# A change to a kernel

A Trainium2 kernel in raw Bass. Each change is traced through the code before it is run; then its result is given, and at the end why.

## The inputs

From the reference program:

~~~python
D_MODEL = 1024
BATCH = 1
SEQ = 512
DEPTH = 2
D_MIX = D_MODEL
D_FF = 4 * D_MODEL
NORM_EPS = 1e-5
SHORT_CONV = 4
ATT_HEAD_DIM = 64
ATT_Q_HEADS = (D_MIX // 2) // ATT_HEAD_DIM
ATT_KV_HEADS = ATT_Q_HEADS // 4
ATT_WINDOW = 128
ROPE_THETA = 500000.0
ROPE_DIM = ATT_HEAD_DIM // 4
ML_HEADS = 4
ML_V_DIM = (D_MIX // 2) // ML_HEADS
ML_QK_DIM = ML_V_DIM // 2
ML_CHUNK = 128
ML_NORM_EPS = 1e-6
SSM_HEAD_DIM = 64
SSM_HEADS = (D_MIX // 2) // SSM_HEAD_DIM
SSM_GROUPS = 2
SSM_STATE = 128
SSM_CHUNK = 128
RW_HEAD_DIM = 64
RW_HEADS = (D_MIX // 2) // RW_HEAD_DIM
RW_DECAY_LORA = 64
RW_AAA_LORA = 64
RW_GATE_LORA = 128
RW_LN_EPS = 64e-5
N_EVEN = (DEPTH + 1) // 2
N_ODD = DEPTH // 2
ATT_Q_W = ATT_Q_HEADS * ATT_HEAD_DIM
ATT_KV_W = ATT_KV_HEADS * ATT_HEAD_DIM
ML_QK_W = ML_HEADS * ML_QK_DIM
ML_V_W = ML_HEADS * ML_V_DIM
EVEN_IN = ATT_Q_W + 2 * ATT_KV_W + 2 * ML_QK_W + 2 * ML_V_W + 2 * ML_HEADS
EVEN_OUT = ATT_Q_W + ML_V_W
SSM_INNER = SSM_HEADS * SSM_HEAD_DIM
~~~

The reference program's inputs, by name, type and shape:

~~~text
x: float32 [1, 512, 1024]
mix_norm: float32 [2, 1024]
mlp_norm: float32 [2, 1024]
w_up: float32 [2, 1024, 4096]
w_down: float32 [2, 4096, 1024]
e_w_in: float32 [1, 1024, 2312]
e_w_out: float32 [1, 1024, 1024]
att_sinks: float32 [1, 8]
ml_conv_w: float32 [1, 4, 512]
ml_conv_b: float32 [1, 512]
ml_i_bias: float32 [1, 4]
ml_f_bias: float32 [1, 4]
ml_norm: float32 [1, 512]
o_w_in: float32 [1, 1024, 3336]
o_w_out: float32 [1, 1024, 1024]
ssm_conv_w: float32 [1, 4, 1024]
ssm_conv_b: float32 [1, 1024]
ssm_dt_bias: float32 [1, 8]
ssm_a_log: float32 [1, 8]
ssm_d: float32 [1, 8]
ssm_norm: float32 [1, 512]
rw_mu: float32 [1, 1792]
rw_w0: float32 [1, 512]
rw_w2: float32 [1, 64, 512]
rw_a0: float32 [1, 512]
rw_a2: float32 [1, 64, 512]
rw_g2: float32 [1, 128, 512]
rw_k_k: float32 [1, 512]
rw_k_a: float32 [1, 512]
rw_r_k: float32 [1, 8, 64]
rw_ln_w: float32 [1, 512]
rw_ln_b: float32 [1, 512]
final_norm: float32 [1024]
~~~

## The kernel

This version passes the check below. Parts that the changes do not touch are left out, as marked.

~~~python
from contextlib import ExitStack
import numpy as np
import concourse.bass as bass
from concourse import mybir
F32 = mybir.dt.float32
F32R = mybir.dt.float32r
ALU = mybir.AluOpType
ACT = mybir.ActivationFunctionType
AX = mybir.AxisListType
P = 128
T = 512
NT = T // P
D = 1024
KT = D // P
FF = 4096
FT = FF // P
SW = P
RING = 4
CUT = 2
NBANK = 8
BANK = 512
NEG = -1.0e30
HUGE = 1.0e38
DECAY_K = float(np.exp(np.float32(-0.5)))
SUB = 32
LEVEL_SIZES = (32, 64)
LEVELS = len(LEVEL_SIZES)
# ... lines 28 to 71 left out
def _offsets(cols):
    at, out = 0, {}
    for name, a in cols:
        out[name] = (at, a.shape[1])
        at += a.shape[1]
    return out, at
MAIN_COLS, EVEN_COLS = _const_columns()
MAIN_AT, MAIN_W = _offsets(MAIN_COLS)
EVEN_AT, EVEN_W = _offsets(EVEN_COLS)
STACK_A = [("mix_norm", 16), ("mlp_norm", 16), ("final_norm", 8), ("ml_conv_w", 16), ("ml_conv_b", 4),
           ("ssm_conv_w", 32), ("ssm_conv_b", 8)]
STACK_B = [("rw_mu", 14), ("rw_w0", 4), ("rw_a0", 4), ("rw_k_k", 4), ("rw_k_a", 4), ("rw_r_k", 4)]
ROWS = [("att_sinks", 8), ("ml_i_bias", 4), ("ml_f_bias", 4), ("ssm_dt_bias", 8), ("ssm_a_log", 8), ("ssm_d", 8),
        ("ml_norm", 512), ("ssm_norm", 512), ("rw_ln_w", 512), ("rw_ln_b", 512)]
def _starts(spec):
    at, out = 0, {}
    for name, n in spec:
        out[name] = at
        at += n
    return out, at
A_AT, A_N = _starts(STACK_A)
B_AT, B_N = _starts(STACK_B)
R_AT, R_N = _starts(ROWS)
E_GATES, E_Q, E_K, E_VA, E_QK, E_V, E_O = 2304, 0, 512, 640, 768, 1280, 1792
GATE_SLOT = E_GATES + 8 - P
EVEN_SLOTS = ([(GATE_SLOT, ("f", "gates"))] + [(E_QK + P * j, ("qk", j)) for j in range(4)]
              + [(E_K, ("k",)), (E_VA, ("f", "v_att"))] + [(E_Q + P * j, ("q", j)) for j in range(4)]
              + [(E_V + P * j, ("f", "v", j)) for j in range(4)] + [(E_O + P * j, ("f", "o", j)) for j in range(4)])
O_Z, O_XBC, O_DT, O_RW = 0, 512, 1536, 1544
RW_ORDER = [12, 13] + list(range(4, 8)) + list(range(4)) + list(range(8, 12))
ODD_SLOTS = ([(O_DT, ("f", "dt"))] + [(O_XBC + P * j, ("xbc", j)) for j in range(8)]
# ... lines 103 to 149 left out
    after = {14: ("ssd_front", 0), 16: ("ssd_back", 0), 17: ("ssd_front", 1), 19: ("ssd_back", 1),
             20: ("ssd_front", 2), 22: ("ssd_back", 2), 23: ("ssd_front", 3), 25: ("ssd_back", 3)}
# ... lines 152 to 161 left out
STAGE_AT = 13056
ARENA = STAGE_AT + 2 * P
class Plan:
    def __init__(self):
        self.turns = [0] * NBANK
        self.at = {}
        self.next = 0
    def put(self, *key, bank=None, times=1):
        if bank is None:
            bank = self.next
            self.next = (self.next + 1) % NBANK
        assert key not in self.at, key
        self.at[key] = (bank, self.turns[bank])
        self.turns[bank] += times
def make_plan():
    plan = Plan()
    put = plan.put
# ... lines 179 to 182 left out
    for layer in range(2):
# ... lines 184 to 218 left out
        else:
# ... lines 220 to 227 left out
                elif kind == "ssd_front":
                    n = item[1]
                    put("x_tok", n)
                    put("b_tok", n)
                    put("a_row", n, 0)
                    put("a_row", n, 1)
                    put("cb", n)
                else:
                    n = item[1]
                    put("y_diag", n)
                    if n:
                        put("y_off", n)
                    if n < NT - 1:
                        put("s_loc", n)
            put("kk_sum")
            for f in range(4):
                put("y_ssm", f)
            for f in range(4):
                put("decay", f)
                put("a", f)
                put("kk_inv", f)
            for n in range(NT):
                put("g_tok", n)
            for n in range(NT):
                put("rv_tok", n)
            for n in range(NT):
                for par in range(2):
                    put("sub", n, par)
            put("bonus")
            for n in range(NT):
                put("rk_tok", n)
                put("rb_tok", n)
                for f in range(4):
                    for par in range(2):
                        put("mats", n, f, par)
                for level in range(LEVELS):
# ... lines 264 to 286 left out
def trunk(nc, dram, out):
    PLAN = make_plan()
    with ExitStack() as ctx:
        def sb(name, width):
            return ctx.enter_context(nc.sbuf_tensor(name, [P, width], F32))
        def sem(name):
            return ctx.enter_context(nc.semaphore(name))
        def cut(tile, at, *shape):
            n = int(np.prod(shape))
            v = tile[:, at:at + n]
            if len(shape) == 2:
                v = v.rearrange("p (a b) -> p a b", b=shape[1])
            if len(shape) == 3:
                v = v.rearrange("p (a b c) -> p a b c", b=shape[1], c=shape[2])
            return v
        ps = ctx.enter_context(nc.psum_tensor("ps", [P, NBANK, BANK], F32))
        h_t = sb("h", KT * T)
        y_t = sb("y_mix", KT * T)
        raw_w = sb("raw_w", RING * KT * SW)[:, :].rearrange("p (r k c) -> p r k c", r=RING, c=SW)
        def sbr(stack, name, width):
            return stack.enter_context(nc.sbuf_tensor(name, [P, width], F32R))
# ... lines 308 to 321 left out
        arena = sb("arena", ARENA)
        rms_t = sb("rms", T)[:, :]
# ... lines 324 to 326 left out
        y_mix = cut(y_t, 0, KT, T)
        def const(name):
            at, w = MAIN_AT[name]
            return main_t[:, at:at + w]
        ident, ones, upper, blocks = const("ident"), const("ones"), const("upper"), const("blocks")
        eps = const("eps")
        def col_a(name, i):
            return cols_t[:, A_AT[name] + i:A_AT[name] + i + 1]
        def col_b(name, i):
            return cols_t[:, A_N + B_AT[name] + i:A_N + B_AT[name] + i + 1]
        def row(name, width):
            return rows_t[:, R_AT[name]:R_AT[name] + width]
        def over(ap, axis, n):
            v = ap.unsqueeze(axis)
            shape = list(v.shape)
            shape[axis] = n
            return v.to_broadcast(shape)
# ... lines 344 to 353 left out
        lora_in = sem("lora_in")
# ... lines 355 to 365 left out
        def bank(key):
            return ps[:, PLAN.at[key][0], :]
        def free(eng, *key):
            b, turn = PLAN.at[key]
            if turn:
                eng.wait_ge(bank_free[b], turn)
            return ps[:, b, :]
        def full(eng, *key):
            b, turn = PLAN.at[key]
            eng.wait_ge(bank_full[b], turn + 1)
            return ps[:, b, :]
        def drained(eng, *key):
            b, turn = PLAN.at[key]
            eng.wait_ge(bank_free[b], turn + 1)
        def full_sem(*key):
            return bank_full[PLAN.at[key][0]]
        def free_sem(*key):
            return bank_free[PLAN.at[key][0]]
# ... lines 384 to 402 left out
        def take(*shape):
            at = pos[0]
            pos[0] += int(np.prod(shape))
            assert pos[0] <= STAGE_AT, pos[0]
            return cut(arena, at, *shape)
        even_t = take(EVEN_W)
        def even_const(name):
            at, w = EVEN_AT[name]
            return even_t[:, at:at + w]
# ... lines 412 to 422 left out
        o_gate = take(NT, 512)
        att_p = [cut(rwkv_raw, 0, 4, 256), cut(rwkv_raw, 1024, 4, 256),
                 relu_t.rearrange("p a t -> p (a t)").rearrange("p (j k) -> p j k", k=256)]
        att_pt = y_mix[:, 4:, :].rearrange("p (a b) t -> p a b t", a=2)
        k_w = cut(arena, conv_at, NT, 256)
        w_ml = cut(late, 0, 4, 4, P)
        k_keep = cut(rwkv_raw, 0, 2, 512)
        dg = cut(arena, conv_at + 1024, 2, 4 * P)
        mtmp = cut(rwkv_raw, 3072, 2, 4 * P)
        qkw = cut(rwkv_raw, 2048, 2, 4 * P)
        n_sb = cut(rwkv_raw, 4096, 2, 2, 129 * 2)
        c_state = cut(rwkv_raw, 4096 + 1032, NT, 2, 129)
        c_tmp = cut(rwkv_raw, 4096 + 1032 + 1032, 2, 129)
        sm_at = [0]
        def tiny(*shape):
            at = sm_at[0]
            sm_at[0] += int(np.prod(shape))
            assert sm_at[0] <= 640
            return cut(small, at, *shape)
        a_mx, a_nm, a_se, a_rs, a_es, a_l = (tiny(3, 4) for _ in range(6))
        gt = tiny(NT, 8)
        fg, af, lf, li, gg, gmax, cmx, mx, marr, mm, dfa, dfb, wi_arg, em_arg = (tiny(NT, 4) for _ in range(14))
# ... lines 445 to 448 left out
        mv = tiny(16, 2)
        raw = cut(rwkv_raw, 0, 14, T + 1)
        pos[0] = 0
        z_tok = take(NT, 512)
# ... lines 453 to 457 left out
        s_state = take(2, 512)
        xdt, xds, s_w, s_t = (cut(arena, xbc_at + j * 1024, 2, 512) for j in range(4))
        s_dg = s_t
        s_m = cut(y_t, 0, 2, 8 * P)
        s_y = y_mix[:, 4:, :]
        pos[0] = 0
        kk_s, b_s, v_tok, g_tok = (cut(late, j * 2048, 4, T) for j in range(4))
        t1, _ = take(T), take(T)
        inv_at = pos[0]
        inv_d = take(8, P)
        inv_t = take(8, P)
        inv_p = take(8, P)
        cum_now, cum_before, cum_exp = (cut(arena, inv_at + j * 2 * T, 2, T) for j in range(3))
        y_rw = take(NT, 512)
        mats_at = pos[0]
        mats = take(8, 4, P)
        mats_rk = cut(arena, mats_at, 4, T)
        decay_s = cut(arena, mats_at + 4 * T, 4, T)
        a_s = cut(y_t, 2048, 4, T)
        k_gain = y_rw
        sums_at = pos[0]
        s_sum = take(512)
        rhs_sb = take(512)
        neg_u = take(512)
        s_rw = take(2, 512)
        sub_tok, sub_prob = (cut(arena, sums_at + j * SUB * SUB, SUB, SUB) for j in range(2))
        sub_tmp = cut(arena, sums_at + 2 * SUB * SUB, 512)
        sub_inv = cut(arena, inv_at, SUB, SUB)
        inv_rows, inv_cols = (cut(rwkv_raw, 8 * (T + 1) + j * SUB * SUB, SUB, SUB) for j in range(2))
        k_tok, bb_tok = (cut(y_t, 2048 + j * 1024, 2, 512) for j in range(2))
        wa2 = lora[:, 0:512]
        g2 = lora[:, 512:1024]
        sm_at[0] = 0
        dtr, dta, dte, dtt, dA = (tiny(NT, 8) for _ in range(5))
        acum = tiny(2, 32)
        nacum, dsx, ea, ds_, dec = (tiny(32) for _ in range(5))
        expa = tiny(8)
        gss = tiny(8)
        bon = tiny(NT, 8)
        e_s = tiny(4, NT)
        e_a = tiny(4, NT)
# ... lines 499 to 501 left out
        names = ("att_max att_exp att_probs halo rope_done kd_v v_ones conv_ready silu_done soft_e soft_l lf_ready "
                 "g_diag g_ready m_diag m_ready wl_ready mexp k_scaled qkw_ready c_ready n_keep hm_done ln_root "
                 "o_sig y_ml_ready ssm_conv ssm_silu s_soft_e s_soft_l da_ready acum_args acum_exps s_diag s_masked "
                 "s_decay s_m_ready xdt_ready s_new xs_kept s_yprod z_silu s_sq s_root y_ssm_ready mixed tanh_done "
                 "gd_sig sgm a_sig cum_args cum_exps kk_sq kk_root rk_ready scales_arg scales tilde mats_ready "
                 "inv_step urhs_ready s_rw_ready ln2_sq ln2_var ln2_root y_rw_ready x_out kkraw inv_zero inv_filled omka_ready k_gained kk_inverted tilde_kr").split()
        S = {n: sem(n) for n in names}
        block = ctx.enter_context(nc.Block())
        @block.sync
        def _(sp):
            sp.dma_start(x_tok_in, dram["x"][0].rearrange("(n p) d -> p n d", p=P)).then_inc(x_in, 16)
            def load(n, src):
                if n >= RING:
                    sp.wait_ge(w_cut, n - RING + 1)
                sp.dma_start(raw_w[:, n % RING], src).then_inc(w_full[n % RING], 16)
# ... lines 517 to 531 left out
            for t in range(NT):
                sp.wait_ge(S["x_out"], 2 * (t + 1))
                sp.dma_start(out[0, t * P:(t + 1) * P, :], arena[:, t * D:(t + 1) * D]).then_inc(out_done, 16)
            sp.wait_ge(out_done, 16 * NT)
        @block.gpsimd
        def _(pool):
            pool.dma_start(main_t[:, :], dram["main_const"]).then_inc(main_in, 16)
            n_stack = 0
            nc.gpsimd.memset(arena[:, STAGE_AT:STAGE_AT + 2 * P], 0.0).then_inc(stack_zero, 1)
            pool.wait_ge(stack_zero, 1)
            stage = {"a": (arena[:, STAGE_AT:STAGE_AT + P], STACK_A, A_AT), "b": (arena[:, STAGE_AT + P:STAGE_AT + 2 * P], STACK_B, B_AT)}
# ... lines 543 to 552 left out
            for name, n in ROWS:
                pool.dma_start(row(name, n), dram[name][0:1, :].to_broadcast([P, n])).then_inc(rows_in, 16)
            pool.dma_start(wa2[0:64, :], dram["rw_w2"][0]).then_inc(lora_in, 16)
            pool.dma_start(wa2[64:128, :], dram["rw_a2"][0]).then_inc(lora_in, 16)
            pool.dma_start(g2, dram["rw_g2"][0]).then_inc(lora_in, 16)
            def low_part(n):
                nc.gpsimd.tensor_tensor(w_lo[:, n % CUT], raw_w[:, n % RING], w_hi[:, n % CUT].bitcast(F32), ALU.subtract).then_inc(w_cut, 1)
# ... lines 560 to 575 left out
        N_STACK = len(STACK_A) + len(STACK_B)
        stage_a, stage_b = arena[:, STAGE_AT:STAGE_AT + P], arena[:, STAGE_AT + P:STAGE_AT + 2 * P]
        @block.tensor
        def _(pe):
            mm = nc.tensor.matmul
            def close(ins, *key):
                ins.then_inc(full_sem(*key), 1)
            def turn(key, parts):
                o = free(pe, *key)
                for j, src in enumerate(parts):
                    ins = nc.tensor.transpose(o[:, j * P:(j + 1) * P], src, ident)
                close(ins, *key)
            def norm(i):
                o = free(pe, "norm", i)
                pe.wait_ge(summed, KT * (i + 1))
                close(mm(o, ones, rms_t, start=True, stop=True), "norm", i)
            def products(pairs):
                for k in range(KT):
                    o, (a_hi, a_lo), (b_hi, b_lo) = pairs(k)
                    mm(o, a_hi, b_hi, start=(k == 0), stop=False)
                    mm(o, a_hi, b_lo, start=False, stop=False)
                    ins = mm(o, a_lo, b_hi, start=False, stop=(k == KT - 1))
                return ins
            def feature_tile(o, slot, hi, lo, before=None):
                def pairs(k):
                    if before:
                        before(k)
                    return o, (w_hi[:, slot, k, :], w_lo[:, slot, k, :]), (hi[:, k, :], lo[:, k, :])
                return products(pairs)
            def operand_ready(phase):
                return lambda k: pe.wait_ge(normed, KT * phase + k + 1)
            def project_in(layer, j):
                n = base["in", layer] + j
                key = (EVEN_SLOTS if layer == 0 else ODD_SLOTS)[j][1]
                pe.wait_ge(w_cut, n + 1)
                close(feature_tile(free(pe, *key), n % CUT, hn_hi, hn_lo,
                                   before=operand_ready(3 * layer) if j == 0 else None), *key)
            def turn_projected(layer, key, buf):
                drained(pe, "f", *key)
                turn(key, [f_tile[layer][:, buf, t * P:(t + 1) * P] for t in range(NT)])
            def project_out(layer):
                for j in range(KT):
                    n = base["out", layer] + j
                    pe.wait_ge(w_cut, n + 1)
                    close(feature_tile(free(pe, "out", layer, j), n % CUT, hid_hi, hid_lo,
                                       before=operand_ready(3 * layer + 1) if j == 0 else None), "out", layer, j)
# ... lines 622 to 731 left out
            def odd():
# ... lines 733 to 774 left out
                                ins = mm(o[:, c], xbc[:, 6 + g, tok], s_state[:, n % 2, c], start=True, stop=True)
                            close(ins, "y_off", n)
                        if n < NT - 1:
                            drained(pe, "b_tok", n)
                            o = free(pe, "s_loc", n)
                            for g in range(2):
                                c = slice(g * 256, g * 256 + 256)
                                ins = mm(o[:, c], b_tok[:, n % 2, g * P:(g + 1) * P], xds[:, n % 2, c],
                                         start=True, stop=True)
                            close(ins, "s_loc", n)
                o = free(pe, "kk_sum")
                for f in range(4):
                    pe.wait_ge(S["kk_sq"], f + 1)
                    ins = mm(o[0:8, :], const("to_head")[:, 8 * f:8 * f + 8], b_s[:, f, :], start=(f == 0), stop=(f == 3))
                close(ins, "kk_sum")
                pe.wait_ge(S["y_ssm_ready"], 1)
                for f in range(4):
                    turn(("y_ssm", f), [s_y[:, n, f * P:(f + 1) * P] for n in range(NT)])
                pe.wait_ge(S["tanh_done"], 1)
                pe.wait_ge(lora_in, 48)
                for f in range(4):
                    close(mm(free(pe, "decay", f), wa2[0:64, f * P:(f + 1) * P], raw[0:64, 12, 1:], start=True, stop=True),
                          "decay", f)
                    close(mm(free(pe, "a", f), wa2[64:128, f * P:(f + 1) * P], raw[64:128, 12, 1:], start=True, stop=True),
                          "a", f)
                    pe.wait_ge(S["kk_inverted"], 1)
                    close(mm(free(pe, "kk_inv", f), const("from_head")[0:8, f * P:(f + 1) * P], rms_t[0:8, :],
                             start=True, stop=True), "kk_inv", f)
                pe.wait_ge(S["gd_sig"], 1)
                for n in range(NT):
                    close(mm(free(pe, "g_tok", n), raw[:, 13, 1 + n * P:1 + (n + 1) * P], g2, start=True, stop=True),
                          "g_tok", n)
                for n in range(NT):
                    turn(("rv_tok", n), [raw[:, 8 + f, 1 + n * P:1 + (n + 1) * P] for f in range(4)])
                sub = {(n, par): free(pe, "sub", n, par) for n in range(NT) for par in range(2)}
                for f in range(4):
                    pe.wait_ge(S["tilde"], f + 1)
                    pe.wait_ge(S["tilde_kr"], f + 1)
                    for (n, par), o in sub.items():
                        r, tok = slice(64 * par, 64 * par + 64), slice(n * P, (n + 1) * P)
                        ins = mm(o[:, f * P:(f + 1) * P], kk_s[r, f, tok], b_s[r, f, tok], start=True, stop=True)
                        if f == 3:
                            close(ins, "sub", n, par)
                pe.wait_ge(S["rk_ready"], 4)
                o = free(pe, "bonus")
                heads = const("heads")
                for n in range(NT):
                    for f in range(4):
# ... lines 823 to 825 left out
                for n in range(NT):
                    tok = slice(n * P, (n + 1) * P)
                    rtok = slice(1 + n * P, 1 + (n + 1) * P)
                    turn(("rk_tok", n), [raw[:, 4 + f, rtok] for f in range(4)])
                    turn(("rb_tok", n), [b_s[:, f, tok] for f in range(4)])
                    for f in range(4):
                        for par in range(2):
                            r = slice(64 * par, 64 * par + 64)
                            o = free(pe, "mats", n, f, par)
                            mm(o[:, 0:P], kk_s[r, f, tok], b_s[r, f, tok], start=True, stop=True)
                            mm(o[:, P:2 * P], raw[r, 4 + f, rtok], kk_s[r, f, tok], start=True, stop=True)
                            mm(o[:, 2 * P:3 * P], raw[r, 4 + f, rtok], raw[r, f, rtok], start=True, stop=True)
                            close(mm(o[:, 3 * P:4 * P], b_s[r, f, tok], raw[r, f, rtok], start=True, stop=True),
                                  "mats", n, f, par)
                    for f in range(4):
# ... lines 841 to 938 left out
        def _(act):
            steps = [0]
            A = nc.scalar.activation
            def link(ins):
                steps[0] += 1
                ins.then_inc(act_step, 1)
                act.wait_ge(act_step, steps[0])
            def drain(dst, *key, src=None, scale=1.0):
                o = full(act, *key)
                A(dst, o if src is None else src, ACT.Copy, scale=scale).then_inc(free_sem(*key), 1)
            next_slot = [0]
            def high_part(n):
                A(w_hi[:, n % CUT], raw_w[:, n % RING], ACT.Copy).then_inc(w_high, 1)
            def cut_next():
                n = next_slot[0]
                if n == n_slots:
                    return
                next_slot[0] += 1
                act.wait_ge(w_full[n % RING], 16 * (n // RING + 1))
                if n >= CUT:
                    b, turn = slot_use[n - CUT]
                    act.wait_ge(bank_full[b], turn + 1)
                    act.wait_ge(w_cut, n - CUT + 1)
                high_part(n)
            def square(i, k):
                n = KT * i + k
                if k >= 2:
                    act.wait_ge(summed, n - 1)
                A(relu_t[:, k % 2, :], h[:, k, :], ACT.Square).then_inc(squared, 1)
            def norm(i):
                o = full(act, "norm", i)
                A(rms_t, o, ACT.Sqrt, scale=1.0 / D, bias=eps[:, 0:1]).then_inc(free_sem("norm", i), 1)
            def cut_normed(i):
                for k in range(KT):
                    act.wait_ge(scaled, KT * (i // 2) + k + 1)
                    A(hn_hi[:, k, :], relu_t[:, k % 2, :], ACT.Copy).then_inc(high, 1)
            def cut_mixed(turned):
                for f in range(4):
                    drained(act, turned, f)
                for k in range(KT):
                    A(hid_hi[:, k, :], y_mix[:, k, :], ACT.Copy).then_inc(high, 1)
            def project_out(layer):
                for k in range(KT):
                    cut_next()
                    drained(act, "out", layer, k)
                    square(2 * layer + 1, k)
                    A(hn_hi[:, k, :], h[:, k, :], ACT.Copy, scale=col_a("mlp_norm", 8 * layer + k)).then_inc(high, 1)
            def mlp(layer):
                def hidden(i, j):
                    b, t0 = PLAN.at["mlp", layer, j]
                    act.wait_ge(bank_free[b], i * 2 + (t0 + 1))
                    A(relu_t[:, j % 2, :], relu_t[:, j % 2, :], ACT.Square).then_inc(hid_square, 1)
                    act.wait_ge(hid_square, i * 8 + (32 * layer + j + 1))
                    A(hid_hi[:, j, :], relu_t[:, j % 2, :], ACT.Copy).then_inc(hid_high, 1)
# ... lines 993 to 1026 left out
            def column_block(tile, j):
                return tile[:, :, j * P:(j + 1) * P]
            turned = 0
            f_count = 0
            def drain_feature(layer, key, buf):
                drain(f_tile[layer][:, buf, :], *key)
# ... lines 1033 to 1093 left out
            for a in range(2):
                drain(k_keep[:, a, :], "k_tok", a)
            for j in range(4):
                drained(act, "o", j)
            A(o_gate, o_gate, ACT.Sigmoid).then_inc(S["o_sig"], 1)
            def ml_root(n):
                act.wait_ge(S["hm_done"], n + 1)
                A(mv[:, 4 * n:4 * n + 4, 1], mv[:, 4 * n:4 * n + 4, 1], ACT.Sqrt, bias=eps[:, 1:2]).then_inc(S["ln_root"], 1)
            for n in range(NT):
                for a in range(2):
                    if n >= 2:
                        act.wait_ge(S["hm_done"], n - 1)
                    drain(n_sb[:, n % 2, a, :], "num", n, a, src=bank(("num", n, a))[:, 0:258])
                if n:
                    ml_root(n - 1)
            ml_root(NT - 1)
            for f in range(4):
                drain(y_mix[:, 4 + f, :], "y_ml", f)
            cut_mixed("y_ml")
            project_out(0)
# ... lines 1114 to 1117 left out
            def ssm_squares(n):
                act.wait_ge(S["z_silu"], n + 1)
                for g in range(2):
                    link(A(rms_t[:, g * 256:(g + 1) * 256], s_y[:, n, g * 256:(g + 1) * 256], ACT.Square,
                           accum_out=gss[:, 2 * n + g:2 * n + g + 1]))
            f_count = 0
            for item in odd_front():
                kind = item[0]
                if kind == "slot":
                    key = ODD_SLOTS[item[1]][1]
                    if key[0] == "f":
                        drain_feature(1, key, f_count % 2)
                        f_count += 1
                    elif key[0] == "xbc":
                        drain(xbc_in[:, key[1], 3:], *key)
                    else:
                        drain(raw[:, key[1], 1:], *key)
                    cut_next()
                    if item[1] == 10:
                        for i in range(8):
                            act.wait_ge(S["ssm_conv"], i + 1)
                            A(xbc[:, i, :], xbc[:, i, :], ACT.Silu).then_inc(S["ssm_silu"], 1)
                elif kind == "turn" and item[1][0] == "z":
                    key = item[1]
                    o = full(act, *key).rearrange("p (n d) -> p n d", n=NT)
                    A(column_block(z_tok, key[1]), o, ACT.Silu).then_inc(free_sem(*key), 1)
                    if key[1] == 2:
                        act.wait_ge(rows_in, 16 * len(ROWS))
                        A(expa, row("ssm_a_log", 8), ACT.Exp)
                        act.wait_ge(S["s_soft_e"], 1)
                        link(A(dta, dta, ACT.Exp, scale=-1.0))
                        A(dta, dta, ACT.Ln, bias=1.0).then_inc(S["s_soft_l"], 1)
                elif kind == "ssd_front":
                    n = item[1]
# ... lines 1152 to 1156 left out
                    if n >= 2:
                        act.wait_ge(S["s_yprod"], n - 1)
                        full(act, "s_loc", n - 2)
                    drain(xs_tok[:, n % 2, :], "x_tok", n)
                    drain(b_tok[:, n % 2, :], "b_tok", n, src=bank(("b_tok", n))[:, 0:256])
                    for half in range(2):
                        act.wait_ge(S["s_masked"], 2 * n + half + 1)
                        for j in range(4):
                            c = 8 * n + 4 * half + j
                            ins = A(s_w[:, half, j * P:(j + 1) * P], s_t[:, half, j * P:(j + 1) * P], ACT.Exp,
                                    bias=nacum[:, c:c + 1])
                        ins.then_inc(S["s_decay"], 1)
                    if n:
                        ssm_squares(n - 1)
            act.wait_ge(S["mixed"], 6)
            for f in range(4):
                A(kk_s[:, f, :], raw[:, 4 + f, 1:], ACT.Copy, scale=col_b("rw_k_k", f)).then_inc(S["kkraw"], 1)
                act.wait_ge(S["kkraw"], f + 1)
                A(b_s[:, f, :], kk_s[:, f, :], ACT.Square).then_inc(S["kk_sq"], 1)
            ssm_squares(NT - 1)
            A(gss, gss, ACT.Sqrt, scale=1.0 / 256, bias=eps[:, 0:1]).then_inc(S["s_root"], 1)
            o = full(act, "kk_sum")
            A(rms_t[0:8, :], o[0:8, :], ACT.Sqrt).then_inc(free_sem("kk_sum"), 1)
            for f in range(4):
                drain(y_mix[:, f, :], "y_ssm", f)
            def ln_root(n):
                act.wait_ge(S["ln2_var"], n + 1)
                A(lnv[:, n, :], lnv[:, n, :], ACT.Sqrt, scale=1.0 / 64, bias=eps[:, 2:3]).then_inc(S["ln2_root"], 1)
            act.wait_ge(S["mixed"], 2)
            A(raw[0:64, 12, 1:], raw[0:64, 12, 1:], ACT.Tanh).then_inc(S["tanh_done"], 1)
            A(raw[:, 13, 1:], raw[:, 13, 1:], ACT.Sigmoid).then_inc(S["gd_sig"], 1)
            act.wait_ge(S["omka_ready"], 1)
            for f in range(4):
                o = full(act, "decay", f)
                A(decay_s[:, f, :], o, ACT.Sigmoid, bias=col_b("rw_w0", f)).then_inc(free_sem("decay", f), 1)
                o = full(act, "a", f)
                A(a_s[:, f, :], o, ACT.Sigmoid, bias=col_b("rw_a0", f)).then_inc(free_sem("a", f), 1)
                drained(act, "a", f)
                A(k_gain[:, f, :], a_s[:, f, :], ACT.Identity, scale=col_b("rw_k_a", f), bias=omka[:, f:f + 1]
                  ).then_inc(S["k_gained"], 1)
            for f in range(4):
                b = f % 2
                if f >= 2:
                    act.wait_ge(S["tilde_kr"], f - 1)
                act.wait_ge(S["cum_args"], f + 1)
                A(cum_exp[:, b, :], cum_now[:, b, :], ACT.Exp, scale=-DECAY_K)
                A(cum_before[:, b, :], cum_before[:, b, :], ACT.Exp, scale=-DECAY_K)
                A(cum_now[:, b, :], cum_now[:, b, :], ACT.Exp, scale=DECAY_K).then_inc(S["cum_exps"], 1)
                if f == 1:
                    for n in range(NT):
                        drain(g_tok[:, n, :], "g_tok", n)
                if f == 2:
                    for n in range(NT):
                        drain(v_tok[:, n, :], "rv_tok", n)
            A(e_s, e_a, ACT.Exp, scale=-DECAY_K).then_inc(S["scales"], 1)
            for n in range(NT):
                o = full(act, "sub", n, 0).rearrange("p (f s) -> p f s", f=4)
                for q in range(P // SUB):
                    rows = slice(q * SUB, (q + 1) * SUB)
                    ins = A(sub_tok[rows, :, n * 8:n * 8 + 8:2].rearrange("p s f -> p f s"), o[rows, :, rows], ACT.Copy,
                            scale=-1.0)
                ins.then_inc(free_sem("sub", n, 0), 1)
            for n in range(NT):
                if n >= 2:
                    full(act, "s_rw", n - 2)
                drain(k_tok[:, n % 2, :], "rk_tok", n)
                drain(bb_tok[:, n % 2, :], "rb_tok", n)
                act.wait_ge(S["inv_zero"], n + 1)
                for src, dst in ((inv_rows, inv_d), (inv_cols, inv_t)):
# ... lines 1226 to 1228 left out
                ins.then_inc(S["inv_filled"], 1)
                drain(rhs_sb, "rhs", n)
                if n:
                    full(act, "s_rw", n - 1)
                drain(neg_u, "u", n, scale=-1.0)
                drain(y_rw[:, n, :], "y", n)
                if n:
                    ln_root(n - 1)
            ln_root(NT - 1)
            for f in range(4):
                drain(y_mix[:, 4 + f, :], "y_rw", f)
            cut_mixed("y_rw")
            project_out(1)
# ... lines 1242 to 1244 left out
            for t in range(NT):
                for half in range(2):
                    o = full(act, "result", t, half)
                    A(arena[:, t * D + half * 512:t * D + half * 512 + 512], o, ACT.Copy).then_inc(S["x_out"], 1)
        @block.vector
        def _(dve):
            steps = [0]
            V = nc.vector
            def link(ins):
                steps[0] += 1
                ins.then_inc(dve_step, 1)
                dve.wait_ge(dve_step, steps[0])
            def sum_squares(i, k):
                n = KT * i + k
                dve.wait_ge(squared, n + 1)
                if k:
                    dve.wait_ge(summed, n)
                    V.tensor_tensor(rms_t, rms_t, relu_t[:, k % 2, :], ALU.add).then_inc(summed, 1)
                else:
                    V.tensor_copy(rms_t, relu_t[:, k % 2, :]).then_inc(summed, 1)
            def norm(i):
                gains = {0: ("mix_norm", 0), 1: ("mlp_norm", 0), 2: ("mix_norm", 8), 3: ("mlp_norm", 8),
# ... lines 1267 to 1281 left out
            def low(i, k):
                phase = [0, 2, 3, 5][i]
                dve.wait_ge(high, KT * phase + k + 1)
                V.tensor_tensor(hn_lo[:, k, :], relu_t[:, k % 2, :], hn_hi[:, k, :].bitcast(F32), ALU.subtract
                                ).then_inc(normed, 1)
                dve.wait_ge(normed, KT * phase + k + 1)
            def low_mixed(layer):
                for k in range(KT):
                    dve.wait_ge(high, KT * (3 * layer + 1) + k + 1)
                    V.tensor_tensor(hid_lo[:, k, :], y_mix[:, k, :], hid_hi[:, k, :].bitcast(F32), ALU.subtract
                                    ).then_inc(normed, 1)
            def project_out(layer):
                def low_gained(k):
                    dve.wait_ge(high, KT * (3 * layer + 2) + k + 1)
                    V.scalar_tensor_tensor(out=hn_lo[:, k, :], in0=h[:, k, :], scalar=col_a("mlp_norm", 8 * layer + k),
                                           in1=hn_hi[:, k, :].bitcast(F32), op0=ALU.mult, op1=ALU.subtract
                                           ).then_inc(normed, 1)
# ... lines 1299 to 1308 left out
                def hidden(i):
                    for j in range(8):
                        b, t0 = PLAN.at["mlp", layer, j]
                        dve.wait_ge(bank_full[b], i * 2 + (t0 + 1))
                        V.scalar_tensor_tensor(out=relu_t[:, j % 2, :], in0=ps[:, b, :], scalar=0.0, in1=rms_t,
                                               op0=ALU.max, op1=ALU.mult).then_inc(bank_free[b], 1)
                        dve.wait_ge(hid_high, i * 8 + (32 * layer + j + 1))
                        V.tensor_tensor(hid_lo[:, j, :], relu_t[:, j % 2, :], hid_hi[:, j, :].bitcast(F32), ALU.subtract
                                        ).then_inc(hid_ready, 1)
                        dve.wait_ge(hid_ready, i * 8 + (32 * layer + j + 1))
                def add(i, j):
                    b, t0 = PLAN.at["mlp", layer, j]
                    dve.wait_ge(bank_full[b], i * 2 + (t0 + 2))
                    V.tensor_tensor(h[:, j, :], h[:, j, :], ps[:, b, :], ALU.add).then_inc(bank_free[b], 1)
# ... lines 1323 to 1333 left out
            def conv(dst, src, w, b, i, tiles, signal):
                link(V.tensor_scalar(dst, src[:, 0:T], col_a(w, i), col_a(b, i), ALU.mult, ALU.add))
                for tap in range(1, 4):
                    ins = V.scalar_tensor_tensor(out=dst, in0=src[:, tap:tap + T], scalar=col_a(w, tap * tiles + i),
                                                 in1=dst, op0=ALU.mult, op1=ALU.add)
                    if tap < 3:
                        link(ins)
                    else:
                        ins.then_inc(signal, 1)
# ... lines 1343 to 1372 left out
            def diag(dst, col, signal):
                V.tensor_tensor(dst.rearrange("p (a t) -> p a t", a=4), over(ident, 1, 4), over(col, 2, P), ALU.mult
                                ).then_inc(signal, 1)
# ... lines 1376 to 1378 left out
            def gate_maxima(n):
                o = full(dve, "g_row", n).rearrange("p (a t) -> p a t", a=4)
                link(V.tensor_reduce(gmax[:, n, :], o, AX.X, ALU.max))
                V.tensor_tensor(mtmp[:, n % 2, :].rearrange("p (a t) -> p a t", a=4), o, over(const("add_ts"), 1, 4),
                                ALU.add).then_inc(free_sem("g_row", n), 1)
                drained(dve, "g_row", n)
                link(V.tensor_reduce(cmx[:, n, :], mtmp[:, n % 2, :].rearrange("p (a t) -> p a t", a=4), AX.X, ALU.max))
                if n + 2 < NT:
                    diag(dg[:, n % 2, :], gg[:, n + 2, :], S["g_diag"])
# ... lines 1388 to 1403 left out
            def weight_exponents(n):
                o = full(dve, "m_row", n).rearrange("p (a t) -> p a t", a=4)
                if n >= 2:
                    dve.wait_ge(S["n_keep"], n - 1)
                V.tensor_tensor(mtmp[:, n % 2, :].rearrange("p (a t) -> p a t", a=4), over(const("add_st"), 1, 4), o,
                                ALU.subtract).then_inc(free_sem("m_row", n), 1)
                drained(dve, "m_row", n)
                dve.sem_inc(S["wl_ready"], 1)
                if n + 2 < NT:
                    diag(dg[:, n % 2, :], mm_[:, n + 2, :], S["m_diag"])
# ... lines 1414 to 1446 left out
            def att_norm(u):
                b = u % 3
                dve.wait_ge(S["att_exp"], u + 1)
                link(V.tensor_tensor(a_l[:, b, :], a_rs[:, b, :], a_es[:, b, :], ALU.add))
                link(V.reciprocal(a_l[:, b, :], a_l[:, b, :]))
                V.tensor_tensor(att_p[b], att_p[b], over(a_l[:, b, :], 2, 256), ALU.mult
                                ).then_inc(S["att_probs"], 1)
# ... lines 1454 to 1481 left out
            def ml_out(n):
                dve.wait_ge(S["ln_root"], n + 1)
                root = mv[:, 4 * n:4 * n + 4, 1]
                link(V.reciprocal(root, root))
                for hh in range(4):
                    j = 4 * n + hh
                    link(V.tensor_scalar(w_ml[:, n, hh, :], w_ml[:, n, hh, :], mv[:, j, 0:1], mv[:, j, 1:2],
                                         ALU.subtract, ALU.mult))
                V.tensor_tensor(o_gate[:, n, :], o_gate[:, n, :], w_ml[:, n].rearrange("p h t -> p (h t)"), ALU.mult
                                ).then_inc(S["y_ml_ready"], 1)
# ... lines 1492 to 1573 left out
            V.memset(xbc_in[:, :, 0:3], 0.0).then_inc(S["halo"], 1)
            V.memset(raw[:, :, 0:1], 0.0).then_inc(S["halo"], 1)
            d_ps = full(dve, "dt").rearrange("p (n c) -> p n c", n=NT)[:, :, 0:8]
            V.tensor_tensor(dtr, d_ps, over(row("ssm_dt_bias", 8), 1, NT), ALU.add).then_inc(free_sem("dt"), 1)
# ... lines 1578 to 1627 left out
            def shift(i):
                drained(dve, "rw", i)
                mixed[0] += 1
                link(V.tensor_tensor(relu_t[:, 1, :], raw[:, i, 0:T], raw[:, i, 1:], ALU.subtract))
                V.scalar_tensor_tensor(out=raw[:, i, 1:], in0=relu_t[:, 1, :], scalar=col_b("rw_mu", i),
                                             in1=raw[:, i, 1:], op0=ALU.mult, op1=ALU.add).then_inc(S["mixed"], 1)
                dve.wait_ge(S["mixed"], mixed[0])
            def ssd_back(n):
                b = n % 2
# ... lines 1637 to 1672 left out
                            ALU.mult, ALU.add).then_inc(S["omka_ready"], 1)
            dve.wait_ge(S["s_root"], 1)
            link(V.reciprocal(gss, gss))
            for n in range(NT):
                for g in range(2):
                    c = slice(g * 256, g * 256 + 256)
                    ins = V.scalar_tensor_tensor(out=s_y[:, n, c], in0=s_y[:, n, c], scalar=gss[:, 2 * n + g:2 * n + g + 1],
                                                 in1=row("ssm_norm", 512)[:, c], op0=ALU.mult, op1=ALU.mult)
                    if (n, g) == (NT - 1, 1):
                        ins.then_inc(S["y_ssm_ready"], 1)
                    else:
                        link(ins)
            drained(dve, "kk_sum")
            link(V.tensor_scalar(rms_t[0:8, :], rms_t[0:8, :], 1e-12, None, ALU.max))
            V.reciprocal(rms_t[0:8, :], rms_t[0:8, :]).then_inc(S["kk_inverted"], 1)
            for f in range(4):
                drained(dve, "y_ssm", f)
            def running_decay(f):
                b = f % 2
                if f >= 2:
                    dve.wait_ge(S["tilde_kr"], f - 1)
                    dve.wait_ge(S["tilde"], f - 1)
                drained(dve, "decay", f)
                c = cum_now[:, b, :]
                link(V.tensor_tensor_scan(c, const("reset"), decay_s[:, f, :], 0.0, ALU.mult, ALU.add))
                chunked = c.rearrange("p (n t) -> p n t", n=NT)
                mid = c[:, P // 2 - 1::P]
                end = c[:, P - 1::P]
                link(V.tensor_tensor(e_a[:, f, :], end, mid, ALU.subtract))
                link(V.tensor_tensor(e_a[:, f, 0:NT - 1], e_a[:, f, 0:NT - 1], mid[:, 1:NT], ALU.add))
                link(V.tensor_copy(lnm[:, f, 0:NT], mid))
                link(V.tensor_tensor(chunked, chunked, over(lnm[:, f, 0:NT], 2, P), ALU.subtract))
                V.tensor_tensor(cum_before[:, b, :], c, decay_s[:, f, :], ALU.subtract).then_inc(S["cum_args"], 1)
            running_decay(0)
            for f in range(4):
                if f < 3:
                    running_decay(f + 1)
                r_, k_ = raw[:, f, 1:], raw[:, 4 + f, 1:]
                o = full(dve, "kk_inv", f)
                V.tensor_tensor(kk_s[:, f, :], kk_s[:, f, :], o, ALU.mult).then_inc(free_sem("kk_inv", f), 1)
                drained(dve, "kk_inv", f)
                dve.wait_ge(S["k_gained"], f + 1)
                link(V.tensor_tensor(k_, k_, k_gain[:, f, :], ALU.mult))
                link(V.tensor_tensor(a_s[:, f, :], a_s[:, f, :], kk_s[:, f, :], ALU.mult))
                V.scalar_tensor_tensor(out=mats_rk[:, f, :], in0=r_, scalar=col_b("rw_r_k", f), in1=k_, op0=ALU.mult,
                                       op1=ALU.mult).then_inc(S["rk_ready"], 1)
                dve.wait_ge(S["cum_exps"], f + 1)
                link(V.tensor_tensor(b_s[:, f, :], a_s[:, f, :], cum_now[:, f % 2, :], ALU.mult))
                dve.wait_ge(S["rk_ready"], f + 1)
                V.tensor_tensor(k_, k_, cum_now[:, f % 2, :], ALU.mult).then_inc(S["tilde"], 1)
# ... lines 1723 to 1739 left out
            def masked(n, f, par):
                o = full(dve, "mats", n, f, par)
                V.scalar_tensor_tensor(out=mats[:, 2 * f + par].rearrange("p a b -> p (a b)"), in0=o, scalar=HUGE,
                                       in1=const("four"), op0=ALU.min, op1=ALU.mult
                                       ).then_inc(free_sem("mats", n, f, par), 1)
            diagonal = sub_inv.rearrange("p t c -> p (t c)")[:, ::SUB + 1]
# ... lines 1746 to 1761 left out
            def zero_inverses(n):
                if n:
                    full(dve, "u", n - 1)
                V.memset(inv_d, 0.0)
                V.memset(inv_t, 0.0).then_inc(S["inv_zero"], 1)
            def ln_stats(n):
                drained(dve, "y", n)
                y8 = h8(y_rw[:, n, :])
                link(V.tensor_reduce(lnm[:, n, :], y8, AX.X, ALU.add))
                link(V.tensor_scalar(lnm[:, n, :], lnm[:, n, :], 1.0 / 64, None, ALU.mult))
                link(V.tensor_tensor(y8, y8, over(lnm[:, n, :], 2, 64), ALU.subtract))
                link(V.tensor_tensor(t1, y_rw[:, n, :], y_rw[:, n, :], ALU.mult))
                V.tensor_reduce(lnv[:, n, :], h8(t1), AX.X, ALU.add).then_inc(S["ln2_var"], 1)
            def ln_out(n):
                dve.wait_ge(S["ln2_root"], n + 1)
                link(V.reciprocal(lnv[:, n, :], lnv[:, n, :]))
                drained(dve, "g_tok", n)
                drained(dve, "rv_tok", n)
                y = y_rw[:, n, :]
                link(V.tensor_tensor(h8(y), h8(y), over(lnv[:, n, :], 2, 64), ALU.mult))
                link(V.tensor_tensor(y, y, row("rw_ln_w", 512), ALU.mult))
                link(V.tensor_tensor(y, y, row("rw_ln_b", 512), ALU.add))
                link(V.tensor_tensor(h8(t1), h8(v_tok[:, n, :]), over(bon[:, n, :], 2, 64), ALU.mult))
                link(V.tensor_tensor(y, y, t1, ALU.add))
                V.tensor_tensor(y, y, g_tok[:, n, :], ALU.mult).then_inc(S["y_rw_ready"], 1)
# ... lines 1787 to 1840 left out
PARAMS = ["x", "w_up", "w_down", "e_w_in", "e_w_out", "o_w_in", "o_w_out", "rw_w2", "rw_a2", "rw_g2"]
def kernel(**inputs):
# ... lines 1843 to 1850 left out
    for name, a in data.items():
        arrays[f"in_{name}"] = a
        dram[name] = nc.dram_tensor(f"in_{name}", a.shape, mybir.dt.from_np(a.dtype), kind="ExternalInput").ap()
    out = nc.dram_tensor("out_0", (1, T, D), F32, kind="ExternalOutput").ap()
# ... lines 1855 to 1858 left out
~~~

## The check

Each version is built for the chip and then run in the instruction-level simulator with its race detector on. The run must end, and the outputs must be finite and agree with the reference within bounds. A version can fail by a data race, a semaphore race, a deadlock, NaN or inf, wrong values, a read of memory that it has not written, or a refusal by the build. The simulator fills memory that was never written with NaN and refuses most reads of bytes that still belong to an earlier tile.

## Change 1, to the kernel above

~~~diff
--- before.py
+++ after.py
@@ -240,12 +240,14 @@
                     if n < NT - 1:
                         put("s_loc", n)
             put("kk_sum")
+            for f in range(5):
+                if f < 4:
+                    put("decay", f)
+                    put("a", f)
+                if f:
+                    put("kk_inv", f - 1)
             for f in range(4):
                 put("y_ssm", f)
-            for f in range(4):
-                put("decay", f)
-                put("a", f)
-                put("kk_inv", f)
             for n in range(NT):
                 put("g_tok", n)
             for n in range(NT):
@@ -473,13 +475,13 @@
         mats = take(8, 4, P)
         mats_rk = cut(arena, mats_at, 4, T)
         decay_s = cut(arena, mats_at + 4 * T, 4, T)
-        a_s = cut(y_t, 2048, 4, T)
         k_gain = y_rw
         sums_at = pos[0]
         s_sum = take(512)
         rhs_sb = take(512)
         neg_u = take(512)
         s_rw = take(2, 512)
+        a_s = cut(arena, sums_at, 4, T)
         sub_tok, sub_prob = (cut(arena, sums_at + j * SUB * SUB, SUB, SUB) for j in range(2))
         sub_tmp = cut(arena, sums_at + 2 * SUB * SUB, 512)
         sub_inv = cut(arena, inv_at, SUB, SUB)
@@ -787,19 +789,21 @@
                     pe.wait_ge(S["kk_sq"], f + 1)
                     ins = mm(o[0:8, :], const("to_head")[:, 8 * f:8 * f + 8], b_s[:, f, :], start=(f == 0), stop=(f == 3))
                 close(ins, "kk_sum")
+                pe.wait_ge(S["tanh_done"], 1)
+                pe.wait_ge(lora_in, 48)
+                for f in range(5):
+                    if f < 4:
+                        close(mm(free(pe, "decay", f), wa2[0:64, f * P:(f + 1) * P], raw[0:64, 12, 1:],
+                                 start=True, stop=True), "decay", f)
+                        close(mm(free(pe, "a", f), wa2[64:128, f * P:(f + 1) * P], raw[64:128, 12, 1:],
+                                 start=True, stop=True), "a", f)
+                    if f:
+                        pe.wait_ge(S["kk_inverted"], 1)
+                        close(mm(free(pe, "kk_inv", f - 1), const("from_head")[0:8, (f - 1) * P:f * P], rms_t[0:8, :],
+                                 start=True, stop=True), "kk_inv", f - 1)
                 pe.wait_ge(S["y_ssm_ready"], 1)
                 for f in range(4):
                     turn(("y_ssm", f), [s_y[:, n, f * P:(f + 1) * P] for n in range(NT)])
-                pe.wait_ge(S["tanh_done"], 1)
-                pe.wait_ge(lora_in, 48)
-                for f in range(4):
-                    close(mm(free(pe, "decay", f), wa2[0:64, f * P:(f + 1) * P], raw[0:64, 12, 1:], start=True, stop=True),
-                          "decay", f)
-                    close(mm(free(pe, "a", f), wa2[64:128, f * P:(f + 1) * P], raw[64:128, 12, 1:], start=True, stop=True),
-                          "a", f)
-                    pe.wait_ge(S["kk_inverted"], 1)
-                    close(mm(free(pe, "kk_inv", f), const("from_head")[0:8, f * P:(f + 1) * P], rms_t[0:8, :],
-                             start=True, stop=True), "kk_inv", f)
                 pe.wait_ge(S["gd_sig"], 1)
                 for n in range(NT):
                     close(mm(free(pe, "g_tok", n), raw[:, 13, 1 + n * P:1 + (n + 1) * P], g2, start=True, stop=True),
@@ -1133,6 +1137,10 @@
                     else:
                         drain(raw[:, key[1], 1:], *key)
                     cut_next()
+                    if item[1] == 17:
+                        act.wait_ge(S["mixed"], 2)
+                        A(raw[0:64, 12, 1:], raw[0:64, 12, 1:], ACT.Tanh).then_inc(S["tanh_done"], 1)
+                        A(raw[:, 13, 1:], raw[:, 13, 1:], ACT.Sigmoid).then_inc(S["gd_sig"], 1)
                     if item[1] == 10:
                         for i in range(8):
                             act.wait_ge(S["ssm_conv"], i + 1)
@@ -1177,14 +1185,9 @@
             A(gss, gss, ACT.Sqrt, scale=1.0 / 256, bias=eps[:, 0:1]).then_inc(S["s_root"], 1)
             o = full(act, "kk_sum")
             A(rms_t[0:8, :], o[0:8, :], ACT.Sqrt).then_inc(free_sem("kk_sum"), 1)
-            for f in range(4):
-                drain(y_mix[:, f, :], "y_ssm", f)
             def ln_root(n):
                 act.wait_ge(S["ln2_var"], n + 1)
                 A(lnv[:, n, :], lnv[:, n, :], ACT.Sqrt, scale=1.0 / 64, bias=eps[:, 2:3]).then_inc(S["ln2_root"], 1)
-            act.wait_ge(S["mixed"], 2)
-            A(raw[0:64, 12, 1:], raw[0:64, 12, 1:], ACT.Tanh).then_inc(S["tanh_done"], 1)
-            A(raw[:, 13, 1:], raw[:, 13, 1:], ACT.Sigmoid).then_inc(S["gd_sig"], 1)
             act.wait_ge(S["omka_ready"], 1)
             for f in range(4):
                 o = full(act, "decay", f)
@@ -1203,6 +1206,8 @@
                 A(cum_before[:, b, :], cum_before[:, b, :], ACT.Exp, scale=-DECAY_K)
                 A(cum_now[:, b, :], cum_now[:, b, :], ACT.Exp, scale=DECAY_K).then_inc(S["cum_exps"], 1)
                 if f == 1:
+                    for i in range(4):
+                        drain(y_mix[:, i, :], "y_ssm", i)
                     for n in range(NT):
                         drain(g_tok[:, n, :], "g_tok", n)
                 if f == 2:
@@ -1685,8 +1690,6 @@
             drained(dve, "kk_sum")
             link(V.tensor_scalar(rms_t[0:8, :], rms_t[0:8, :], 1e-12, None, ALU.max))
             V.reciprocal(rms_t[0:8, :], rms_t[0:8, :]).then_inc(S["kk_inverted"], 1)
-            for f in range(4):
-                drained(dve, "y_ssm", f)
             def running_decay(f):
                 b = f % 2
                 if f >= 2:
~~~

### Trace

1. The diff, hunk by hunk.
   - Plan: after `kk_sum` come five trips putting decay, a and the delayed `kk_inv`, then `y_ssm`. The 16 puts are the same ones, so later keys keep their banks.
   - `a_s` moves from `y_t` words 2048.. to `arena` at `sums_at`.
   - PE: the decay/a/`kk_inv` matmuls, with `tanh_done` and `lora_in`, now precede `y_ssm_ready` and the `y_ssm` transposes.
   - ACT: Tanh and Sigmoid of raw rows 12 and 13 move to slot 17.
   - ACT: the `y_ssm` drains leave the place after `kk_sum` and go into the exponent loop at `f == 1`, before the `g_tok` drains.
   - DVE: the four `drained(dve, "y_ssm", f)` waits go.

2. Does PE's order match the plan? The plan gives d0 a0, d1 a1 k0, d2 a2 k1, d3 a3 k2, k3, y0..y3. PE's loop issues decay and a for f < 4, then `kk_inv` f-1, with f = 4 giving k3 alone, then y_ssm 0..3, then `g_tok`. The orders agree, so the turn numbers on each bank are consistent.

3. Is the new `a_s` free of live data?
   - The second layout: t1 and its neighbour 0..1024, inv_d/inv_t/inv_p 1024..4096, y_rw 4096..6144, mats 6144..10240. So `sums_at` = 10240 and `a_s` covers 10240..12288.
   - `s_rw` still ends at 12800, below `STAGE_AT` 13056; `a_s` takes no extra words.
   - Its later tenants are `sub_tok` (10240..11264) and `sub_prob` (11264..12288). ACT writes `sub_tok` after `full(act, "sub", n, 0)`. PE closes that only after `S["tilde"]` reaches 4, and DVE increments tilde after its last `a_s` read, which is linked. This is closed.
   - Earlier tenants come from the SSM layout, whose `take` lines are partly left out. Before its first `a_s` write ACT has passed `z_silu` 4 in `ssm_squares(NT - 1)`, `omka_ready`, and `full(act, "a", 0)`. The last stands behind every SSD matmul, because the Trainium skill's TensorE page says matmuls complete in program order. `ssd_back` is partly left out, so its exact reads cannot be listed; nothing printed reads that area later.

4. Why the move matters: `s_y = y_mix[:, 4:, :]` is `y_t` 2048..4096, the old `a_s`. With `y_ssm` transposed later, the old place would clash. The new one does not. `k_tok` and `bb_tok` also sit there, but ACT writes them after its own `y_ssm` drains, hence after PE's reads of `s_y`.

5. Do the removed DVE waits guard anything else? DVE next writes `cum_now`, `e_a`, `lnm`, `kk_s`, `b_s`; none is in `y_mix`. `low_mixed` reads `y_mix` after `high`, which ACT raises after the drains. This closes too.

6. Tanh at slot 17 waits `mixed >= 2`. `RW_ORDER` starts with 12 and 13. The interleaving in `odd_front` is left out, so whether DVE's two shifts can run by then is not decided here.

7. Bank positions, counted from `kk_sum` = 0, modulo 8, since each put takes `self.next`: d0 1, a0 2, d1 3, a1 4, k0 5, d2 6, a2 7, k1 8→0, d3 9→1, a3 10→2, k2 11→3, k3 12→4, y0 13→5, y1 14→6, y2 15→7, y3 16→0, g0 17→1, g1 18→2, g2 19→3, g3 20→4. Previous users: d3 waits for d0, a3 for a0, k2 for d1, k3 for a1, all freed by ACT's sigmoid loop. y0 waits for k0, y3 for k1, g2 for k2, g3 for k3, all freed by DVE.

8. First trips. PE issues d0 a0 d1 a1, then waits `kk_inverted`. ACT does `s_root` and the `kk_sum` Sqrt; DVE normalises `s_y`, raises `y_ssm_ready`, then `kk_inverted`. ACT's sigmoid loop frees d0..a3, so PE reaches k3. DVE runs `running_decay(0)`, `(1)`, frees k0, waits `cum_exps` 1. ACT f = 0 gives it. Nothing sticks here.

9. Middle trip. ACT f = 1 raises `cum_exps` to 2 and enters the drains. y0 needs k0: freed. DVE f = 1: `running_decay(2)` needs tilde 1 and `tilde_kr` 1 (the latter's increments are left out), then k1 is freed, so y3 can be written and drained. DVE gets `cum_exps` 2 and finishes f = 1.

10. Can the `g_tok` drains at ACT f = 1 finish? g0 and g1 need d3 and a3: freed. g2 needs k2: DVE f = 2 runs `running_decay(3)`, takes `full(dve, "kk_inv", 2)` and frees bank 3, so g2 goes through. g3 needs bank 4 freed by DVE's `kk_inv` 3 multiply, the first step of trip f = 3 after `full`. Before that DVE trip f = 2 must pass `dve.wait_ge(S["cum_exps"], f + 1)`, that is 3.

11. Who raises `cum_exps` to 3? ACT's third `A(cum_now...)` at f = 2, issued after the f = 1 block, which ends in `drain(g_tok[:, 3, :], "g_tok", 3)`. That drain waits `bank_full` of bank 4, which PE raises only after `free(pe, "g_tok", 3)`. So ACT waits for PE, PE for DVE's `kk_inv` 3, DVE for ACT's third exponent: a cycle on in-order queues.

12. Did the earlier order have the same cycle? There, with y at 1..4 and d0 at 5, positions 9..12 were a1, k1, d2, a2, the previous users of g0..g3. Of these only k1 is DVE's, freed in trip f = 1 before any need of `cum_exps` 3. k3 was at 16, met by rv_tok 3 (24), which ACT drains only at f = 2 after raising `cum_exps` 3. No cycle there; the new order creates it.

13. Weighing. The placement of `a_s` and the removed waits close on printed lines; slot 17 rests on unseen ones. The three-way wait of ACT, PE and DVE over bank 4 holds on every schedule, since each engine's wait is fixed in its own program order. The forecast is a deadlock at `g_tok` 3.

Verdict before the run: it deadlocks (chance of passing: 3 in 100).

### Result

The version deadlocked.

~~~text
DeadlockException: Deadlock detected!
simulate(): machine quiescent with 44 timeline(s) still parked — deadlock:
  core 0 I-309: parked on SemWait { wait: SyncWait { sync_type: semaphore, id: 121, ant_name: Some("w_cut"), wait_mode: sem_ge_imm, wait_value: Some(121), wait_reg: None }, receive_overhead_ns: 0 }
  core 0 I-3436: parked on SemWait { wait: SyncWait { sync_type: semaphore, id: 114, ant_name: Some("bank_free6"), wait_mode: sem_ge_imm, wait_value: Some(35), wait_reg: None }, receive_overhead_ns: 29 }
~~~

## Trying a fix

Steps 10 and 11 found this cycle. The bank_free6 >= 35 line is likely PE's wait before g_tok 3, if relative bank 4 is bank 6. The w_cut >= 121 line is another timeline, likely a weight load stalled behind it.

~~~diff
--- before.py
+++ after.py
@@ -1209,7 +1209,7 @@
                     for i in range(4):
                         drain(y_mix[:, i, :], "y_ssm", i)
+                if f == 2:
                     for n in range(NT):
                         drain(g_tok[:, n, :], "g_tok", n)
-                if f == 2:
                     for n in range(NT):
                         drain(v_tok[:, n, :], "rv_tok", n)
~~~

ACT now raises cum_exps to 3 before it drains g_tok, so DVE finishes trip 2 and frees kk_inv 3. PE can then write g_tok 3 and the rv_tok tiles, whose banks the y_ssm drains freed. Drain order, counts and space stay the same. The risk is a wait in the left-out lines, or a race in the moved a_s that the deadlock hid. Chance of passing: 85 in 100.

The patched version passed the check.

The pass confirms that draining `g_tok` after the third `cum_exps` increment breaks the cycle, and it removes the forecast's doubts about `a_s` and the left-out waits for this check; it was not run on a chip. The patch cures the fault with no added wait. It gives up draining `g_tok` before the third exponents. Which timelines the message's lines belong to stays a guess, marked likely in the try. No other printed drain needs the same repair.

## Why change 1 failed

The rule comes from the code's waits: a drain may stand before an increment only if the last user of its bank is freed without that increment. Before the change the last user of `g_tok` 3's bank was a 2, which ACT itself freed in its sigmoid loop, and `kk_inv` 3 shared its bank with `rv_tok` 3, drained at `f == 2`.

The Trainium skill's PSUM page makes the ScalarE and VectorE queues strict FIFO, and its hang page lists unsatisfiable waits as a cause, so a chip would hang too.

The trace in hindsight. The trace's forecast was right, and by the real cause: steps 10 and 11 decided it, with the counts of steps 7 and 12 recounted and correct.

Step 3's list of later tenants is incomplete: besides `sub_tok` and `sub_prob`, `s_sum`, `rhs_sb`, `neg_u` and the first 512 words of `s_rw` lie in the new `a_s`.

Step 5's list of what DVE writes next omits `cum_before`, `a_s`, `mats_rk` and the key rows of `raw`. None of them is in `y_mix`, so its finding is unchanged. Step 13 is too strong in saying that the placement of `a_s` closes "on printed lines", since step 3 itself says that `ssd_back` is partly left out.

Steps 3, 6 and 9 leaned on left-out lines. The patched version keeps the moved `a_s`, the removed DVE waits and Tanh at slot 17, which settles those doubts for the simulator's check.

To carry over. When matmul outputs are reordered in a rotating bank plan, find the previous user of each bank that a drain waits for, and check that freeing it does not need an increment which the draining engine issues only after that drain.
